# A change to a kernel

A Trainium2 kernel in raw Bass. Each change is traced through the code before it is run; then its result is given, and at the end why.

## The inputs

From the reference program:

~~~python
D_MODEL = 1024
BATCH = 1
SEQ = 256
DEPTH = 2
DEC_BATCH = 8
DEC_SEQ = 4
PAST_LEN = 2048
PAGE_SIZE = 128
MIX_WIDTH = D_MODEL
CONV_WIDTH = MIX_WIDTH // 2
CONV_K = 3
DN_HEADS = 4
DN_HEAD_DIM = (MIX_WIDTH - CONV_WIDTH) // DN_HEADS
DN_WIDTH = DN_HEADS * DN_HEAD_DIM
DN_CONV_K = 4
DN_CHUNK = 64
D_FF = 2816
N_EXPERTS = 8
TOP_K = 2
D_EXPERT = D_FF // 2
N_DENSE = (DEPTH + 1) // 2
N_MOE = DEPTH // 2
DEEPNORM_ALPHA = (2.0 * DEPTH) ** 0.25
DEEPNORM_BETA = (8.0 * DEPTH) ** -0.25
LN_EPS = 1e-5
RMS_EPS = 1e-6
OFF_CB = 0
OFF_CC = OFF_CB + CONV_WIDTH
OFF_CH = OFF_CC + CONV_WIDTH
OFF_QKV = OFF_CH + CONV_WIDTH
OFF_Z = OFF_QKV + 3 * DN_WIDTH
OFF_BETA = OFF_Z + DN_WIDTH
OFF_A = OFF_BETA + DN_HEADS
P_TOTAL = OFF_A + DN_HEADS
kernel_name = 'hymba_conv_gdn_deepnorm_adaln_step'
F32 = jnp.float32
_drawn_inputs = setup_inputs
def setup_inputs(seed: int = 0) -> dict:
    key = jax.random.key(seed)
    ks = jax.random.split(key, 32)
    nrm = jax.random.normal
    d = D_MODEL
    dt = jnp.exp(jax.random.uniform(ks[10], (DEPTH, DN_HEADS), F32, np.log(1e-3), np.log(1e-1)))
    return {
        'x_prompt': nrm(ks[0], (BATCH, SEQ, d), F32),
        'x_sample': nrm(ks[1], (DEC_BATCH, DEC_SEQ, d), F32),
        'state_conv': nrm(ks[2], (DEPTH, DEC_BATCH, CONV_K - 1, CONV_WIDTH), F32),
        'state_dn_conv': nrm(ks[3], (DEPTH, DEC_BATCH, DN_CONV_K - 1, 3 * DN_WIDTH), F32),
        'state_dn': 0.1 * nrm(ks[4], (DEPTH, DEC_BATCH, DN_HEADS, DN_HEAD_DIM, DN_HEAD_DIM), F32),
        'c_prompt': nrm(ks[5], (BATCH, d), F32),
        'c_sample': nrm(ks[6], (DEC_BATCH, d), F32),
        'w_in': nrm(ks[7], (DEPTH, d, P_TOTAL), F32) * d ** -0.5,
        'conv_w': nrm(ks[8], (DEPTH, CONV_K, CONV_WIDTH), F32) * CONV_K ** -0.5,
        'dn_conv_w': nrm(ks[9], (DEPTH, DN_CONV_K, 3 * DN_WIDTH), F32) * DN_CONV_K ** -0.5,
        'a_log': jnp.log(jax.random.uniform(ks[11], (DEPTH, DN_HEADS), F32, 1.0, 16.0)),
        'dt_bias': dt + jnp.log(-jnp.expm1(-dt)),
        'dn_norm_w': 1.0 + 0.02 * nrm(ks[12], (DEPTH, DN_HEAD_DIM), F32),
        'w_out': nrm(ks[13], (DEPTH, MIX_WIDTH, d), F32) * MIX_WIDTH ** -0.5 * DEEPNORM_BETA,
        'w_ada': nrm(ks[14], (DEPTH, d, 6 * d), F32) * d ** -0.5 * 0.2,
        'b_ada': 0.02 * nrm(ks[15], (DEPTH, 6 * d), F32),
        'ln_g': 1.0 + 0.02 * nrm(ks[16], (DEPTH, 2, d), F32),
        'ln_b': 0.02 * nrm(ks[17], (DEPTH, 2, d), F32),
        'w_ff_gate': nrm(ks[18], (N_DENSE, d, D_FF), F32) * d ** -0.5,
        'w_ff_up': nrm(ks[19], (N_DENSE, d, D_FF), F32) * d ** -0.5,
        'w_ff_down': nrm(ks[20], (N_DENSE, D_FF, d), F32) * D_FF ** -0.5 * DEEPNORM_BETA,
        'w_router': nrm(ks[21], (N_MOE, d, N_EXPERTS), F32) * d ** -0.5,
        'b_router': 0.01 * nrm(ks[22], (N_MOE, N_EXPERTS), F32),
        'w_exp_gate': nrm(ks[23], (N_MOE, N_EXPERTS, d, D_EXPERT), F32) * d ** -0.5,
        'w_exp_up': nrm(ks[24], (N_MOE, N_EXPERTS, d, D_EXPERT), F32) * d ** -0.5,
        'w_exp_down': nrm(ks[25], (N_MOE, N_EXPERTS, D_EXPERT, d), F32) * D_EXPERT ** -0.5 * DEEPNORM_BETA,
    }
def setup_inputs(seed=0):
    import zlib
    import numpy as np
    out = dict(_drawn_inputs(seed))
    spreads = {}
    factors = {'dn_norm_w': 7.359, 'b_router': 4.078}
    for name, (base, spread) in spreads.items():
        noise = np.random.default_rng([zlib.crc32(name.encode()), seed]).standard_normal(out[name].shape)
        drawn = base * np.exp(spread * noise) if base else spread * noise
        out[name] = jnp.asarray(drawn.astype(out[name].dtype))
    for name, factor in factors.items():
        out[name] = (out[name] * factor).astype(out[name].dtype)
    return out
~~~

## The kernel

This version passes the check below. Parts that the changes do not touch are left out, as marked.

~~~python
from contextlib import ExitStack
import concourse.bass as bass
from concourse import mybir
F32 = mybir.dt.float32
F32R = mybir.dt.float32r
ALU = mybir.AluOpType
ACT = mybir.ActivationFunctionType
AX_X = mybir.AxisListType.X
P = 128
D = 1024
KT = D // P
NP_ = 256
NSEQ = 8
NT = 4
NS = NSEQ * NT
N = NP_ + NS
DEPTH = 2
# ... lines 18 to 27 left out
FF = 2816
FT = FF // P
NE = 8
DX = FF // 2
XT = DX // P
QTR = KT // 2
# ... lines 34 to 36 left out
NU = 9
# ... lines 38 to 42 left out
W_IN = [('k', 8), ('k', 9), ('q', 6), ('q', 7), ('v', 10), ('v', 11),
        ('z', 12), ('z', 13), ('c', 2), ('h', 4), ('c', 3), ('h', 5), ('b', 0), ('b', 1)]
ADA_CB = 6 * D // 512
# ... lines 46 to 50 left out
XUP = 2 * XCB
# ... lines 52 to 58 left out
DENSE = 2
CAPS = [min(N, 2 * N // (r + 1)) for r in range(NE)]
CAPS = [c + c % 2 for c in CAPS]
SLOTS = []
# ... lines 63 to 106 left out
def boxes(i, w_):
    cs = columns(i, w_)
    wide = cs[0][1] - cs[0][0]
    last = cs[-1][1] - cs[-1][0]
    n_ = SLOTS[i][2]
# ... lines 112 to 129 left out
def ada_ends(l, c):
# ... lines 131 to 139 stand in the diff
            if ada:
                a = ada.pop(0)
                if last:
                    s.append(('adaT', *last.pop()))
                s.append(('ada', *a))
                if ada_ends(*a):
                    last.append(a)
    def flush():
        if last:
            s.append(('adaT', *last.pop()))
    def tile(l, m, t):
        s.append(('pt', l, m, t))
    for l in range(DEPTH):
# ... lines 153 to 160 left out
        fill = [(m, t) for m in range(6, 14) for t in range(2)]
# ... lines 162 to 173 left out
        def one(*names):
            for name in names:
                s.append((name, l))
# ... lines 177 to 184 stand in the diff
        tile(l, 0, 1)
# ... lines 186 to 246 left out
        more_ada()
        solve('X', 32)
# ... lines 249 to 257 stand in the diff
        if l == 0:
            filler(2)
# ... lines 260 to 265 stand in the diff
        s += [('wh', l, 0), ('wl', l, 0)]
# ... lines 267 to 282 left out
        if l == 0:
            more_ada()
# ... lines 285 to 303 stand in the diff
    assert not ada and not last
    return s
STEPS = steps_of()
# ... lines 307 to 310 left out
def banks_of(step):
    k = step[0]
    one = lambda *b: {x: 1 for x in b}
# ... lines 314 to 357 left out
    if k == 'c2':
        return one(7, 2, 3)
# ... lines 360 to 368 stand in the diff
    out = []
# ... lines 370 to 373 left out
        elif s[0] in ('pt', 'wo') and s[3] == 0:
# ... lines 375 to 379 left out
UP_CB = FF // 256
# ... lines 381 to 387 left out
SPLITS = []
for _s, (_n, _m, _a) in zip(STEPS, POS):
    if _s[0] == 'wo' and _s[3] == 0:
        SPLITS.append((_n, BLK))
# ... lines 392 to 397 stand in the diff
def half_of(m):
# ... lines 399 to 404 stand in the diff
    for _b, _k in banks_of(_s).items():
        _f[_b] += _k
    if _s[0] == 'c0':
# ... lines 408 to 413 stand in the diff
    return {(12, 1): 4, (13, 0): 3, (13, 1): 5}.get((m, t), (2, 3, 5)[(2 * (m - 8) + t - 1) % 3])
HOMES = [home_of(*x) for x in THREE]
LOADS = []
_f = [0] * 8
for _s, (_n, _m, _a) in zip(STEPS, POS):
# ... lines 419 to 440 left out
def rep(ap, at, n):
    a = ap.unsqueeze(at)
    shape = list(a.shape)
    shape[at] = n
    return a.broadcast_to(shape)
def program(nc, ins, outs, steps=None):
    steps = STEPS if steps is None else steps
    with ExitStack() as ctx:
# ... lines 449 to 451 left out
        def S(name):
            if name not in sems:
                sems[name] = ctx.enter_context(nc.semaphore(name))
            return sems[name]
        bank = [ctx.enter_context(nc.psum_tensor(f"bank{i}", [P, 512], F32)) for i in range(8)]
        full = [S(f"bank_full{i}") for i in range(8)]
        read = [S(f"bank_read{i}") for i in range(8)]
# ... lines 459 to 464 left out
        xT = sb("xT", [P, KT, N])
        UH = sb("UH", [P, KT, N], F32R)
# ... lines 467 to 469 left out
        UM = nc.alloc_sbuf_tensor_at("UM", [P, KT, N], F32, offset=um_at)
        ul_at = nc.sbuf_base - 4 * KT * N
        mod = sb("mod", [P, 2, 6 * KT, 1 + NSEQ])
        pT = sb("pT", [P, 3, P])
        ident = sb("ident", [P, P])
        ones = sb("ones", [P, P])
        tri = sb("tri", [P, P])
        eps = sb("eps", [P, 3])
# ... lines 478 to 499 left out
        base = nc.sbuf_base
        base = (base + 63) // 64 * 64
        limit = nc.sbuf_usable_end
        def at(name, off, shape, dt=F32):
            n = 1
            for x in shape[1:]:
                n *= x
            assert base + 4 * (off + n) <= limit, (name, base + 4 * (off + n) - limit)
            return nc.alloc_sbuf_tensor_at(name, shape, dt, offset=base + 4 * off)
        U = P * NU
# ... lines 510 to 514 left out
        T_O = o; o += U
        TT_O = o; o += U
# ... lines 517 to 522 left out
        QD_O = o; o += 4 * P
# ... lines 524 to 549 left out
        U32 = at("U32", T_O, [P, KT, N])
# ... lines 551 to 581 left out
        CIN = at("CIN", 3 * D + 3 * P, [1 + NSEQ, D])
        CSI = at("CSI", 3 * D + 3 * P + D, [1 + NSEQ, D])
# ... lines 584 to 590 stand in the diff
        UAB = at("UAB", TT_O + KT * N + 2 * N + 2 * NS, [P, 2, KT, 1 + NSEQ])
        XAB = at("XAB", TT_O + KT * N + 2 * N + 2 * NS + 2 * KT * (1 + NSEQ), [P, 2, KT])
# ... lines 593 to 596 left out
        WR = at("WR", QD_O, [P, KT, 32])
# ... lines 598 to 660 left out
        GSL = at_m("GSL", o, [P, len(SLOTS)]); o += len(SLOTS)
# ... lines 662 to 696 left out
        def _(sp):
# ... lines 698 to 710 left out
            def step(s, i, base):
# ... lines 712 to 786 left out
                elif k == 'moe':
                    wg, wu, wd = ins['w_exp_gate'], ins['w_exp_up'], ins['w_exp_down']
                    for g, (r, b, kk, w_) in enumerate(XG):
                        if g == 0:
                            sp.wait_ge(S("experts_ranked"), 1)
                        if b == 0:
                            eid = sp.value_load(EID[0:1, r:r + 1], min_val=0, max_val=NE - 1)
                        if g < RAW:
# ... lines 795 to 801 stand in the diff
                            src = (wg, wu)[b % 2][0, bass.ds(eid, 1), :, b // 2 * 256:b // 2 * 256 + w_]
# ... lines 803 to 818 left out
        def _(pool):
            count = [0]
            def then(ins_):
                count[0] += 1
                ins_.then_inc(S("pool_step"), 1)
                pool.wait_ge(S("pool_step"), count[0])
# ... lines 825 to 874 left out
            keep(v, [[NT, NSEQ]], NT - 1, -1)
# ... lines 876 to 881 stand in the diff
                    s4 = slice(4 * q, 4 * q + 4)
                    for h in range(H):
                        dec = EG[:, 4, h * NS:h * NS + NS].rearrange("p (s t) -> p s t", t=NT)[:, s4, NT - 1]
                        op = pool.tensor_tensor(SD[:, s4, h, :], SD[:, s4, h, :], rep(dec, 2, P), ALU.mult)
# ... lines 886 to 893 stand in the diff
                if base[b] + nth - 1 > 0:
                    pe.wait_ge(read[b], base[b] + nth - 1)
# ... lines 896 to 924 left out
            def rest_block(g):
# ... lines 926 to 933 left out
                if b < SUP:
                    ci, up, half = b // 4, b // 2 % 2, b % 2
                    x_, to = UG[:, 4 * half:4 * half + 4, SLOTS[i][1]:SLOTS[i][1] + n_], 2 * up + 1
                    first, last = half == 0, half == 1
# ... lines 938 to 944 left out
                else:
                    h, q = DOWN[b - SUP]
                    x_, to = HRX[:, 4 * q:4 * q + kk, P:P + n_], (5 if h else 7)
                    first, last = q == 0, q == 2
                    pe.wait_ge(S("rest_hx_made"), 3 * rs + q + 1)
                    if first and h == 0:
                        pe.wait_ge(S("y_scaled"), DENSE * XDB)
                        pe.wait_ge(S("sc_read"), 4 * rs)
# ... lines 953 to 955 left out
                for k in range(kk):
                    for q, (c0, c1) in enumerate(columns(i, w_)):
                        mm = pe.matmul(bank[to][n_ * q:n_ * q + n_, 0:c1 - c0], x_[:, k, :], w[:, k, c0:c1],
                                       start=first and k == 0, stop=last and k == kk - 1)
                mm.then_inc(S("rest_mm"), 1)
# ... lines 961 to 968 stand in the diff
# ... lines 969 to 974 left out
            def spin(b, c, n):
                for _ in range(n):
# ... lines 977 to 982 stand in the diff
# ... lines 983 to 987 left out
            def step(s, i, base):
# ... lines 989 to 1095 left out
                elif k in ('pt', 'pa'):
# ... lines 1097 to 1100 left out
                    late = ('pa', *s[1:]) in STEPS
# ... lines 1102 to 1108 left out
                elif k == 'wo':
# ... lines 1110 to 1117 left out
                    elif t == 0:
                        wh = hi[half_of(x)][:, :].rearrange("p (k n) -> p k n", k=KT)
                        wl = lo[half_of(x)][:, :].rearrange("p (k n) -> p k n", k=KT)
                        for ds in [W_LOW[0:6]] + [(d,) for d in W_LOW[6:]]:
                            for y in range(2):
                                if y == 1 and ds[0] == W_LOW[0]:
                                    fill(base, 1)
                                for d in ds:
                                    if y == 0:
                                        pe.wait_ge(S("w_split"), KT * l + W_LOW.index(d) + 1)
                                    mm = mm3(bank[y][:, 0:N], wh[:, d, y * P:y * P + P], wl[:, d, y * P:y * P + P],
# ... lines 1129 to 1139 stand in the diff
                    sum_rows(SQ if s[2] == 'k' else SQQ).then_inc(full[2], 1)
                elif k == 'sp':
# ... lines 1142 to 1322 left out
                elif k == 'on':
                    pe.wait_ge(S("o_squared"), l + 1)
                    fill(base, 2)
                    sum_rows(SQO).then_inc(full[2], 1)
                elif k == 'cs_out':
# ... lines 1328 to 1330 left out
                        mm = pe.transpose(bank[6][0:18, j * P:j * P + P], CSC[:, j, :], ident[:, :])
# ... lines 1332 to 1364 stand in the diff
                    def up_block(r, b, first):
                        name, v = lo_of(m + b)
                        pe.wait_ge(S(name), r * 6 + v)
                        pair = b % 2
                        c = b // 2
                        if not (first and c == 0):
                            pe.wait_ge(S("ffn_gate_read") if pair == 0 else S("ffn_up_read"), r * 3 + c)
                        if r == 0 and b == 0 and first:
                            s_ = half_of(m)
# ... lines 1374 to 1380 stand in the diff
                                        mm = mm3(bank[t][:, 0:N], wh[:, k, t * P:t * P + P], wl[:, k, t * P:t * P + P],
                                                 UH[:, k, :], UL[:, k, :], k == 0, k == KT - 1)
# ... lines 1383 to 1385 left out
                        mm.then_inc(S("ffn_mm"), 1)
# ... lines 1387 to 1394 left out
                    pe.wait_ge(S("ffn_gate_read"), UP_CB)
                    for r in range(0, 2):
                        for c in range(2):
                            for q in range(3):
# ... lines 1399 to 1402 left out
                                if q == 0:
                                    pe.wait_ge(S(f"down_read{c}"), r + 1)
# ... lines 1405 to 1414 stand in the diff
                    pe.matmul(bank[7][0:TT, 2 * P:P + WMAX], ones[:, 0:TT], tri[:, 0:WMAX - P], start=True, stop=False)
                    pe.matmul(bank[7][0:TT, 2 * P:P + WMAX], ones[:, 0:TT], ones[:, 0:WMAX - P], start=False,
# ... lines 1417 to 1426 left out
                        fill(base, b)
# ... lines 1428 to 1433 stand in the diff
                        if q == QTR - 1:
# ... lines 1435 to 1619 left out
                    for g in range(XFIRST[DENSE], NX):
# ... lines 1621 to 1652 left out
                        if rs > 0 and b in (0, 2, 4, 6):
                            pair = b // 2
# ... lines 1655 to 1677 left out
        def _(act):
            def got(base, b, nth=1):
                act.wait_ge(full[b], base[b] + nth)
# ... lines 1681 to 1684 left out
            def hi_part(m):
                n, cols = SPLITS[m]
                act.wait_ge(S(f"raw_full{n % RAW}"), 16 * (n // RAW + 1))
                act.activation(hi[half_of(m)][:, 0:cols], raw[:, n % RAW, 0:cols], ACT.Copy).then_inc(S("hi_made"), 1)
            def x_hi(g):
# ... lines 1690 to 1693 left out
                act.activation(hi_x[q][:, 0:XG[g][2] * XG[g][3]], x_raw(g), ACT.Copy).then_inc(S("x_hi_made"), 1)
# ... lines 1695 to 1697 left out
            def scale_x(ab):
                for d in range(KT):
# ... lines 1700 to 1705 stand in the diff
                b, = src_banks
                got(base, b)
                act.activation(dst, bank[b][:, 0:N], ACT.Ln, bias=eps[:, eps_col:eps_col + 1], scale=scale).then_inc(read[b], 1)
                act.wait_ge(read[b], base[b] + 1)
                act.activation(dst, dst, ACT.Exp, scale=-0.5).then_inc(S(name), 1)
            def step(s, i, base):
# ... lines 1712 to 1714 left out
                if k == 'start':
                    act.wait_ge(S("c_loaded"), 32)
                    act.activation(CSI[:, :], CIN[:, :], ACT.Silu).then_inc(S("c_silu"), 1)
                    for d in range(1, KT, 2):
                        got(base, d)
                        act.copy(xT[:, d, :], bank[d][:, 0:N]).then_inc(read[d], 1)
                    past_in(0)
                elif k == 'params':
                    act.wait_ge(S("par_made"), 1)
                    act.activation(par[:, 1, :, :], par[:, 1, :, :], ACT.Exp).then_inc(S("a_exp"), 1)
                elif k == 'ada':
                    if ada_ends(l, s[2]):
                        act.wait_ge(S("ada_used"), a + 2)
# ... lines 1728 to 1734 stand in the diff
                        if l == 1 and q == 0:
                            act.wait_ge(full[7], base[7] + 1)
                            act.copy(IOTA[:, :], bank[7][0:TT, P:P + WMAX]).then_inc(read[7], 1)
                elif k == 'xs':
                    act.wait_ge(S("u_made"), QTR * (2 * l + 1))
                    if l == 0:
                        act.activation(xT[:, :, :], xT[:, :, :], ACT.Copy, scale=ALPHA).then_inc(S("x_scaled"), 1)
# ... lines 1742 to 1764 left out
                elif k == 'ts':
# ... lines 1766 to 1779 left out
                    act.activation(home[HOMES[j]][:, :, :], src, ACT.Copy).then_inc(S("tile_hi"), 1)
                elif k == 'og':
# ... lines 1782 to 1788 stand in the diff
                        what, blk_ = W_IN[s[2]]
                        if what == 'b' and (blk_, t) != (0, 1):
                            act.wait_ge(read[b], base[b] + 1)
                            act.activation(WIH[:, blk_ * 2 + t, :], CH[:, blk_ * 2 + t, 0:N], ACT.Copy).then_inc(S("w_hi"), 1)
# ... lines 1793 to 1852 left out
                elif k == 'tokk' or k == 'tokv':
# ... lines 1854 to 1856 left out
                    for q, b in enumerate((2, 3, 6) if k == 'tokk' else (7, 2, 3)):
                        got(base, b)
                        for x, u in enumerate([4 * q + y for y in range(4)] if q < 2 else [8]):
                            mm = act.activation(dst[:, u, :], bank[b][:, x * P:x * P + P], ACT.Copy,
                                                scale=small[:, sc + u:sc + u + 1])
# ... lines 1862 to 1891 left out
                elif k == 'cs_out':
                    got(base, 6)
                    act.copy(NSC[:, :], bank[6][0:18, :]).then_inc(read[6], 1)
                    act.wait_ge(read[6], base[6] + 1)
# ... lines 1896 to 1917 stand in the diff
                        hb = m + b + 2
                        act.wait_ge(S(f"raw_full{(n + b + 2) % RAW}"), r * 16 + 16 * ((n + b + 2) // RAW + 1))
                        act.activation(hi[half_of(hb)][:, :], raw[:, (n + b + 2) % RAW, :], ACT.Copy).then_inc(S("hi_made"), 1)
# ... lines 1921 to 1927 left out
                        else:
                            act.wait_ge(S("hf_made"), c + 1)
                            act.activation(HH[:, bass.ds(c * 2, 2), :], HF[:, :, :], ACT.Copy).then_inc(S("hh_made"), 1)
# ... lines 1931 to 1937 left out
                    for b in range(2 * UP_CB, FFN_BLOCKS):
# ... lines 1939 to 1944 stand in the diff
                    def ut_hi(x):
# ... lines 1946 to 1951 left out
                    act.activation(PR[:, :, :], PR[:, :, :], ACT.Exp).then_inc(S("router_exp"), 1)
# ... lines 1953 to 1992 left out
                    for g in range(XFIRST[DENSE], NX):
# ... lines 1994 to 2028 left out
                        if r == NE - 2 and b in (2, 4, 6, 8):
# ... lines 2030 to 2033 left out
                            else:
                                n_ = CAPS[NE - 1]
                                act.activation(G7[0:n_, (j - 2) * 512:(j - 1) * 512], bank[3][0:n_, :], ACT.Copy,
                                               scale=GSL[0:n_, len(SLOTS) - 1:len(SLOTS)]).then_inc(read[3], 1)
# ... lines 2038 to 2071 left out
        def _(dve):
            count = [0]
            count_u = [0]
            def then(ins_):
                count[0] += 1
                ins_.then_inc(S("dve_step"), 1)
                dve.wait_ge(S("dve_step"), count[0])
            def got(base, b, nth=1):
                dve.wait_ge(full[b], base[b] + nth)
# ... lines 2081 to 2083 left out
            def add_scaled(src, d, l, g, tmp):
                gate = mod[:, l, g * KT + d, :]
                dve.scalar_tensor_tensor(xT[:, d, 0:NP_], src[:, 0:NP_], gate[:, 0:1], xT[:, d, 0:NP_],
                                         ALU.mult, ALU.add)
                then(dve.tensor_tensor(tmp.rearrange("p (s t) -> p s t", s=NSEQ),
# ... lines 2089 to 2101 stand in the diff
                dve.tensor_tensor(v, v, rep(add[:, d, 1:], 3, NT), ALU.add).then_inc(S("u_made"), 1)
            def u_low(l, q):
                dve.wait_ge(S("uh_made"), QTR * l + q + 1)
                v = slice(2 * q, 2 * q + 2)
                dve.tensor_tensor(UL[:, v, :], U32[:, v, :], UH[:, v, :].bitcast(F32), ALU.subtract).then_inc(S("u_split"), 1)
            def w_low(l, d, x):
                dve.wait_ge(S("w_hi"), KT * l + W_HI.index(d) + 1)
                dve.tensor_tensor(WIL[:, d, :], x, WIH[:, d, :].bitcast(F32), ALU.subtract).then_inc(S("w_split"), 1)
            def low(n, m, r, b):
                s_ = half_of(m + b)
                cols = BLK if b < 2 * UP_CB else DOWN_K[(b - 2 * UP_CB) % 3] * 256
                dve.wait_ge(S("hi_made"), r * 6 + (m + b + 1))
                dve.tensor_tensor(lo[s_][:, 0:cols], raw[:, (n + b) % RAW, 0:cols],
                                  hi[s_][:, 0:cols].bitcast(F32), ALU.subtract).then_inc(S("lo_made"), 1)
# ... lines 2116 to 2120 left out
            def step(s, i, base):
# ... lines 2122 to 2146 left out
                elif k == 'adaT':
                    c = s[2]
                    got(base, 5)
                    for x in range(2 if paired(l, c) else 4):
# ... lines 2151 to 2156 left out
                        bias = rep(pT[:, 0, l * 48 + d0:l * 48 + d0 + 4], 2, 9)
# ... lines 2158 to 2195 left out
                elif k in ('pt', 'wo'):
                    t = s[3]
# ... lines 2198 to 2203 stand in the diff
                        last = add_scaled(bank[b], 2 * s[2] + t, l, 2, WTM[:, t, :])
                        last.then_inc(read[b], 1)
                        if s[2] == 3 and t == 1:
                            dve.wait_ge(read[b], base[b] + 1)
                            dve.nop().then_inc(S("x_added"), 1)
                    else:
                        what, blk_ = W_IN[s[2]]
# ... lines 2211 to 2467 left out
                elif k == 'wc':
# ... lines 2469 to 2486 stand in the diff
                    dve.wait_ge(read[5], base[5])
                    l2, s2 = (which + 1) // 2, (which + 1) % 2
                    sh, sc = (3 * KT, 4 * KT) if s2 else (0, KT)
# ... lines 2490 to 2499 stand in the diff
                        if l == 1:
                            dve.wait_ge(S("sd_stored"), 32)
# ... lines 2502 to 2519 stand in the diff
                    dve.wait_ge(S("sd_stored"), 16)
                    dve.wait_ge(S("sp_stored"), 16)
                    def finish(r, c):
                        j = r * 3 + c
                        low(n, m, r, 2 * c + 2)
                        dve.wait_ge(S("ffn_mm"), r * 6 + (2 * c + 2))
# ... lines 2526 to 2537 left out
                    for c in range(2):
                        dve.nop().then_inc(S(f"down_read{c}"), 1)
# ... lines 2540 to 2546 left out
                    for cb in range(4):
# ... lines 2548 to 2556 stand in the diff
                elif k == 'moe':
# ... lines 2558 to 2779 left out
~~~

## The check

Each version is built for the chip and then run in the instruction-level simulator with its race detector on. The run must end, and the outputs must be finite and agree with the reference within bounds. A version can fail by a data race, a semaphore race, a deadlock, NaN or inf, wrong values, a read of memory that it has not written, or a refusal by the build. The simulator fills memory that was never written with NaN and refuses most reads of bytes that still belong to an earlier tile.

## Change 1, to the kernel above

~~~diff
--- before.py
+++ after.py
@@ -131,9 +131,7 @@
     return c % 2 == 1 if paired(l, c) else c % 4 == 3
 def steps_of():
     s = [('start',), ('params',)]
-    early = [(0, c) for c in range(ADA_CB)] + [(1, c) for c in range(4)]
-    late = [(1, c) for c in range(4, ADA_CB)]
-    ada = list(early)
+    ada = [(l, c) for l in range(DEPTH) for c in range(ADA_CB)]
     last = []
     def more_ada(n=1):
         for _ in range(n):
@@ -177,8 +175,6 @@
         if l > 0:
             one('st_in')
         s.append(('u', l, 0))
-        if l > 0:
-            more_ada()
         one('st_cp', 'ba')
         tile(l, 0, 0)
         one('ba2')
@@ -249,9 +245,12 @@
         one('v8')
         filler()
         solve('Y', 32)
-        more_ada()
+        if l == 0:
+            more_ada()
         solve('X', 64)
         filler()
+        if l == 0:
+            more_ada()
         solve('Y', 64)
         filler()
         one('tokv')
@@ -260,6 +259,8 @@
         filler()
         one('wt')
         filler()
+        if l == 0:
+            more_ada()
         one('c0')
         filler()
         one('c1')
@@ -285,19 +286,15 @@
         s += [('su', l, 1), ('sm', l, 1), ('wo', l, 2, 0), ('sa', l, 1), ('wo', l, 2, 1)]
         more_ada()
         one('sd_out')
-        s += [('wo', l, 3, 0), ('wo', l, 3, 1)]
-        s.append(('lnm', l, 0))
-        more_ada()
-        s.append(('lnv', l, 0))
+        s.append(('wo', l, 3, 0))
         flush()
+        s += [('wo', l, 3, 1), ('lnm', l, 0)]
+        if l == 0:
+            more_ada(2)
         s += [('nu', l, 0), ('u', l, 1)]
         if l == 0:
             s += [('ffn', l), ('lnm', l, 1)]
             more_ada()
-            s.append(('lnv', l, 1))
-            flush()
-            assert not ada
-            ada += late
             s.append(('nu', l, 1))
         else:
             s += [('moe', l)]
@@ -360,9 +357,7 @@
     if k == 'su':
         return one(2, 3, 6, 7)
     if k == 'lnm':
-        return one(6)
-    if k == 'lnv':
-        return one(7)
+        return one(6, 7)
     return {}
 def positions():
     n = m = a = 0
@@ -392,6 +387,16 @@
     if _s[0] == 'ffn':
         SPLITS += [(_n + _b, BLK) for _b in range(2 * UP_CB)]
         SPLITS += [(_n + 2 * UP_CB + _b, DOWN_K[_b % 3] * 256) for _b in range(12)]
+NORM_POOL = (1, 2)
+DVE_DOES = ("uab", "mean", "var", "centre0", "centre1", "scale0", "centre3", "scale3")
+POOL_DOES = ("sum", "sum_squares", "centre2", "scale1", "scale2")
+ACT_DOES = ("mean_squared", "log")
+def norm_count(does, which, what):
+    return len(does) * which + does.index(what) + 1
+def normed(which, q):
+    if q in NORM_POOL:
+        return "norm_pool", norm_count(POOL_DOES, which, f"scale{q}")
+    return "norm_dve", norm_count(DVE_DOES, which, f"scale{q}")
 F0 = next(p[1] for t, p in zip(STEPS, POS) if t[0] == 'ffn')
 def lo_of(m):
     return "lo_made", m + 1
@@ -399,6 +404,7 @@
     return (m + 1) % SPLIT
 THREE = [s[1:] for s in STEPS if s[0] == 'ts']
 TILE_FULL = {}
+ADDED = {}
 C0_FULL = []
 _f = [0] * 8
 for _s in STEPS:
@@ -408,6 +414,8 @@
         C0_FULL.append(_f[3])
     if _s[0] == 'pt':
         TILE_FULL[_s[1:]] = _f[_s[3]]
+    if _s[0] == 'wo':
+        ADDED[_s[1:]] = _f[_s[3]]
 def home_of(l, m, t):
     if (m, t) < (8, 1):
         return t
@@ -584,7 +592,9 @@
         ROW = at("ROW", 3 * D + 3 * P + 2 * D, [1, 16])
         PBR = at("PBR", 3 * D + 3 * P + 2 * D + 16, [P, 2, 2, H])
         PTM = at("PTM", 3 * D + 3 * P + 2 * D + 32, [P, 4, H])
-        XSQ = at("XSQ", TT_O, [P, KT, N])
+        XSQ = nc.alloc_sbuf_tensor_at("XSQ", [P, KT, N], F32, offset=ul_at)
+        XSUM = at("XSUM", 2 * FT * N, [P, 2, N])
+        MSQ = at("MSQ", TT_O + KT * N + 2 * N + 2 * NS + 2 * KT * (2 + NSEQ), [P, N])
         LNM = at("LNM", TT_O + KT * N, [P, N])
         LNR = at("LNR", TT_O + KT * N + N, [P, N])
         WTM = at("WTM", TT_O + KT * N + 2 * N, [P, 2, NS])
@@ -795,7 +805,7 @@
                             name, v = slot_freed(g)
                             sp.wait_ge(S(name), v)
                         elif g < XRAW:
-                            sp.wait_ge(S("x_added"), 3)
+                            sp.wait_ge(S("x_added"), 4)
                         else:
                             sp.wait_ge(S("x_mm"), g - XRAW + 1)
                         if r < DENSE and b < XUP:
@@ -876,6 +886,28 @@
             then(pool.memset(eps[:, 0:1], LN_EPS))
             then(pool.memset(eps[:, 1:2], RMS_EPS))
             pool.memset(eps[:, 2:3], 1.0).then_inc(S("consts_made"), 1)
+            def sum_pair(which, q):
+                for x, src in enumerate((xT, XSQ)):
+                    if x == 1:
+                        pool.wait_ge(S("x_squared"), 5 * which + q + 1)
+                    for d in ((2 * q, 2 * q + 1) if q else (1,)):
+                        op = pool.tensor_tensor(XSUM[:, x, :], src[:, 0, :] if d == 1 else XSUM[:, x, :], src[:, d, :], ALU.add)
+                        if d < 5:
+                            then(op)
+                    if q == 2:
+                        op.then_inc(S("norm_pool"), 1)
+            def norm_part(which):
+                c2, (a, b) = 2, NORM_POOL
+                pool.wait_ge(S("norm_dve"), norm_count(DVE_DOES, which, "mean"))
+                v = xT[:, 2 * c2:2 * c2 + 2, :]
+                pool.tensor_tensor(v, v, rep(LNM[:, :], 1, 2), ALU.subtract).then_inc(S("norm_pool"), 1)
+                pool.wait_ge(S("ln_rstd"), which + 1)
+                pool.wait_ge(S("norm_dve"), norm_count(DVE_DOES, which, "centre1"))
+                v = xT[:, 2 * a:2 * a + 2, :]
+                pool.tensor_tensor(v, v, rep(LNR[:, :], 1, 2), ALU.mult).then_inc(S("norm_pool"), 1)
+                pool.wait_ge(S("norm_pool"), norm_count(POOL_DOES, which, "centre2"))
+                v = xT[:, 2 * b:2 * b + 2, :]
+                pool.tensor_tensor(v, v, rep(LNR[:, :], 1, 2), ALU.mult).then_inc(S("norm_pool"), 1)
             for l in range(DEPTH):
                 pool.wait_ge(full[3], C0_FULL[l])
                 for q in range(2):
@@ -886,8 +918,18 @@
                     op.then_inc(S("sd_decayed"), 1)
                 pool.wait_ge(S("o_squared"), l + 1)
                 pool.tensor_tensor(OT[:, :, :], OT[:, :, :], Z[:, :, :], ALU.mult).then_inc(S("o_z"), 1)
-            pool.wait_ge(S("o_squared"), DEPTH)
-            pool.memset(WR[:, :, :], 0.0).then_inc(S("router_cleared"), 1)
+                if l == DEPTH - 1:
+                    pool.memset(WR[:, :, :], 0.0).then_inc(S("router_cleared"), 1)
+                for q in range(3):
+                    pool.wait_ge(read[0], ADDED[l, q, 0])
+                    pool.wait_ge(read[1], ADDED[l, q, 1])
+                    sum_pair(2 * l, q)
+                norm_part(2 * l)
+                if l == 0:
+                    for q in range(3):
+                        pool.wait_ge(S(f"down_read{q % 2}"), q // 2 + 2)
+                        sum_pair(1, q)
+                    norm_part(1)
         @block.tensor
         def _(pe):
             def fill(base, b, nth=1):
@@ -961,8 +1003,8 @@
             def rest_due(g):
                 if g + REST_AHEAD in REST:
                     rest_block(g + REST_AHEAD)
-            def mean_part(d):
-                return pe.matmul(bank[6][:, 0:N], ones[:, :], xT[:, d, :], start=(d == 0), stop=(d == KT - 1))
+            def sum_part(x, src, first=False, last=False):
+                return pe.matmul(bank[6 + x][:, 0:N], ones[:, :], src, start=first, stop=last)
             def turn_past(l, base):
                 pe.wait_ge(S("past_loaded"), 32 * (l + 1))
                 fill(base, 6)
@@ -977,6 +1019,8 @@
                     pe.matmul(bank[b][:, c:c + P], ones[:, :], ident[:, :], start=True, stop=True)
             def ba_pair(l, q):
                 pe.wait_ge(S("u_made"), QTR * 2 * l + q + 1)
+                if l > 0 and q > 0:
+                    pe.wait_ge(S("u_wide"), 3 * (2 * l - 1) + q)
                 for d in (2 * q, 2 * q + 1):
                     mm = pe.matmul(bank[7][32 * (d % 4):32 * (d % 4) + 32, 0:N], wba[:, l, d, :], UM[:, d, :],
                                    start=(d < 4), stop=(d >= 4))
@@ -1129,11 +1173,6 @@
                                              WIH[:, d, :], WIL[:, d, :], d == W_LOW[0], d == W_LOW[-1])
                                 if ds[-1] == W_LOW[-1]:
                                     mm.then_inc(full[y], 1)
-                    if s[2] == 3:
-                        if t == 0:
-                            fill(base, 6)
-                        for d in (range(4), range(4, 6))[t]:
-                            mean_part(d)
                 elif k == 'ss':
                     pe.wait_ge(S("squared"), 2 * H * l + H * (1 if s[2] == 'k' else 2))
                     fill(base, 2)
@@ -1332,33 +1371,22 @@
                     mm.then_inc(full[6], 1)
                 elif k == 'lnm':
                     which = 2 * l + s[2]
+                    fill(base, 6)
+                    fill(base, 7)
+                    if s[2] == 1:
+                        pe.wait_ge(S("x_added"), 2)
+                    for x in range(2):
+                        pe.wait_ge(S("norm_pool"), norm_count(POOL_DOES, which, ("sum", "sum_squares")[x]))
+                        sum_part(x, XSUM[:, x, :], first=True)
                     if s[2] == 0:
-                        pe.wait_ge(S("x_added"), which + 1)
-                        parts = (6, 7)
-                    elif l % 2 == 0:
-                        pe.wait_ge(S("down_read0"), 3)
-                        mean_part(4)
-                        mean_part(5)
-                        pe.wait_ge(S("x_added"), which + 1)
-                        parts = (6, 7)
-                    else:
-                        for pair in range(4):
-                            pe.wait_ge(S("sc_read"), 4 * (NE - DENSE - 1) + pair + 1)
-                            if pair < 3:
-                                mean_part(2 * pair)
-                                mean_part(2 * pair + 1)
-                        parts = (6, 7)
-                    for d in parts:
-                        mm = mean_part(d)
-                    mm.then_inc(full[6], 1)
-                elif k == 'lnv':
-                    which = 2 * l + s[2]
-                    fill(base, 7)
-                    for d in range(KT):
-                        if d % 2 == 0:
-                            pe.wait_ge(S("x_squared"), QTR * which + d // 2 + 1)
-                        mm = pe.matmul(bank[7][:, 0:N], ones[:, :], XSQ[:, d, :], start=(d == 0), stop=(d == KT - 1))
-                    mm.then_inc(full[7], 1)
+                        pe.wait_ge(read[0], base[0])
+                    sum_part(0, xT[:, 6, :])
+                    pe.wait_ge(S("x_squared"), 5 * which + 4)
+                    sum_part(1, XSQ[:, 6, :])
+                    pe.wait_ge(S("x_added"), (1, 3, 4)[which])
+                    sum_part(0, xT[:, 7, :], last=True).then_inc(full[6], 1)
+                    pe.wait_ge(S("x_squared"), 5 * which + 5)
+                    sum_part(1, XSQ[:, 7, :], last=True).then_inc(full[7], 1)
                 elif k == 'ffn':
                     for b in (0, 1, 2, 3, *DOWN_BANKS[1]):
                         fill(base, b)
@@ -1374,7 +1402,7 @@
                             wh = hi[s_][:, :].rearrange("p (k n) -> p k n", k=KT)
                             wl = lo[s_][:, :].rearrange("p (k n) -> p k n", k=KT)
                             for q in range(QTR):
-                                spin(3, 0, 17 if q == 0 else 3)
+                                spin(3, 0, 5 if q == 0 else 1)
                                 pe.wait_ge(S("u_split"), QTR * l + q + 1)
                                 for t in range(2):
                                     for k in (2 * q, 2 * q + 1):
@@ -1405,10 +1433,9 @@
                                 for t in range(2):
                                     mm = tiles(None, DOWN_BANKS[c][t], t, m2 + b, DOWN_K[q], HH[:, 8 * q:8 * q + DOWN_K[q], :],
                                                HL[:, 8 * q:8 * q + DOWN_K[q], :], start=(q == 0), stop=(q == 2))
+                                    if (r, c, q, t) == (1, 1, 2, 0):
+                                        mm.then_inc(S("down6_made"), 1)
                                 mm.then_inc(S("ffn_mm"), 1)
-                            if r == 1:
-                                mean_part(2 * c)
-                                mean_part(2 * c + 1)
                 elif k == 'moe':
                     fill(base, 7)
                     pe.matmul(bank[7][0:TT, P:2 * P], ones[:, 0:TT], tri[:, :], start=True, stop=True)
@@ -1428,6 +1455,8 @@
                     for q in range(QTR):
                         spin(5, 0, 11 if q == 0 else 3)
                         pe.wait_ge(S("u_made"), QTR * (2 * l + 1) + q + 1)
+                        if q > 0:
+                            pe.wait_ge(S("u_wide"), 3 * 2 * l + q)
                         for d in (2 * q, 2 * q + 1):
                             mm = pe.matmul(bank[6][32 * (d % 4):32 * (d % 4) + 32, 0:N], WR[:, d, :], U32[:, d, :],
                                            start=(d < 4), stop=(d >= 4))
@@ -1700,6 +1729,8 @@
                     op = act.activation(xT[:, d, :], xT[:, d, :], ACT.Identity, bias=ab[:, 1, d:d + 1],
                                         scale=ab[:, 0, d:d + 1])
                 op.then_inc(S("x_scaled"), 1)
+            def squares(d, n_):
+                act.activation(XSQ[:, d:d + n_, :], xT[:, d:d + n_, :], ACT.Square).then_inc(S("x_squared"), 1)
             def exps():
                 act.preload_act_table_set("natural_log_exp_and_others")
             def rsqrt(dst, src_banks, base, scale, eps_col, name):
@@ -1728,7 +1759,34 @@
                         if base[5] > 0:
                             act.wait_ge(full[5], base[5])
                         act.copy(adas[:, :], bank[4][:, :]).then_inc(read[4], 1)
-                elif k == 'u' and s[2] == 1:
+                elif k == 'nu':
+                    which = 2 * l + s[2]
+                    U_ = U32 if s[2] == 0 else UM
+                    act.wait_ge(S("norm_dve"), norm_count(DVE_DOES, which, "uab"))
+                    for q in range(QTR):
+                        act.wait_ge(S(normed(which, q)[0]), normed(which, q)[1])
+                        ds = (2 * q, 2 * q + 1)
+                        if q > 0:
+                            for d in ds:
+                                op = act.activation(U_[:, d, 0:NP_], xT[:, d, 0:NP_], ACT.Identity,
+                                                    bias=UAB[:, 1, d, 0:1], scale=UAB[:, 0, d, 0:1])
+                            op.then_inc(S("u_wide"), 1)
+                        if which == 0:
+                            if q == 0:
+                                for d in ds:
+                                    act.activation(UH[:, d, 0:NP_], xT[:, d, 0:NP_], ACT.Identity,
+                                                   bias=UAB[:, 1, d, 0:1], scale=UAB[:, 0, d, 0:1])
+                                act.wait_ge(S("u_made"), QTR * (which + 1) + q + 1)
+                                act.activation(UH[:, 0:2, NP_:N], U_[:, 0:2, NP_:N], ACT.Copy).then_inc(S("uh_made"), 1)
+                            else:
+                                act.wait_ge(S("u_made"), QTR * (which + 1) + q + 1)
+                                act.wait_ge(S("u_wide"), 3 * which + q)
+                                act.activation(UH[:, 2 * q:2 * q + 2, :], U_[:, 2 * q:2 * q + 2, :],
+                                               ACT.Copy).then_inc(S("uh_made"), 1)
+                            if q == 1:
+                                hi_part(m + 1)
+                elif k == 'u' and s == ('u', 1, 1):
+                    act.wait_ge(S("u_wide"), 3 * (2 * l + 1))
                     for q in range(QTR):
                         act.wait_ge(S("u_made"), QTR * (2 * l + 1) + q + 1)
                         act.activation(UH[:, 2 * q:2 * q + 2, :], U32[:, 2 * q:2 * q + 2, :], ACT.Copy).then_inc(S("uh_made"), 1)
@@ -1782,7 +1840,16 @@
                     for h in range(H):
                         act.wait_ge(read[(2, 3, 6, 7)[h]], base[(2, 3, 6, 7)[h]])
                         act.activation(WIH[:, CT + h, :], OT[:, h, :], ACT.Copy).then_inc(S("w_hi"), 1)
-                elif k in ('pt', 'wo'):
+                elif k == 'wo':
+                    if s[2] > 0 and s[3] == 0:
+                        if s == ('wo', 0, 3, 0):
+                            act.wait_ge(full[1], base[1])
+                            act.wait_ge(S("nst_stored"), 64)
+                            hi_part(m + 1)
+                        for b in (0, 1):
+                            act.wait_ge(read[b], base[b])
+                        squares(2 * s[2] - 2, 2)
+                elif k == 'pt':
                     t = s[3]
                     b = t
                     if k == 'pt':
@@ -1896,22 +1963,22 @@
                     store(outs[2][l, 0], NSC[0:2, :], "nsc_stored")
                     store(outs[5][l].rearrange("s k c -> (s k) c"), NSC[2:18, :], "nsc_stored")
                 elif k == 'lnm':
+                    which = 2 * l + s[2]
                     if s[2] == 0:
-                        for b in (0, 1):
-                            act.wait_ge(full[b], base[b])
-                        if l == 0:
-                            act.wait_ge(S("nst_stored"), 64)
-                            hi_part(m)
-                    elif l + 1 < DEPTH:
+                        act.wait_ge(read[0], base[0])
+                    else:
+                        act.wait_ge(S("x_added"), 2)
+                    squares(6, 1)
+                    act.wait_ge(S("x_added"), (1, 3, 4)[which])
+                    squares(7, 1)
+                    got(base, 6)
+                    act.activation(MSQ[:, :], bank[6][:, 0:N], ACT.Square, scale=1.0 / D).then_inc(S("norm_act"), 1)
+                    act.wait_ge(S("norm_dve"), norm_count(DVE_DOES, which, "var"))
+                    act.activation(LNR[:, :], LNR[:, :], ACT.Ln, bias=eps[:, 0:1]).then_inc(S("norm_act"), 1)
+                    act.wait_ge(S("norm_act"), norm_count(ACT_DOES, which, "log"))
+                    act.activation(LNR[:, :], LNR[:, :], ACT.Exp, scale=-0.5).then_inc(S("ln_rstd"), 1)
+                    if s[2] == 1:
                         past_in(l + 1)
-                    exps()
-                    for q in range(QTR):
-                        act.wait_ge(S("x_centred"), QTR * (2 * l + s[2]) + q + 1)
-                        act.activation(XSQ[:, 2 * q:2 * q + 2, :], xT[:, 2 * q:2 * q + 2, :], ACT.Square).then_inc(S("x_squared"), 1)
-                elif k == 'lnv':
-                    rsqrt(LNR[:, :], (7,), base, 1.0 / D, 0, "ln_rstd")
-                    if s == ('lnv', 0, 0):
-                        hi_part(m + 1)
                 elif k == 'ffn':
                     def after(r, b):
                         act.wait_ge(S("ffn_mm"), r * 6 + (b + 1))
@@ -1939,6 +2006,13 @@
                         act.wait_ge(S("ffn_mm"), b + 1)
                         if m + b + 2 < splits:
                             hi_part(m + b + 2)
+                        x = b - 2 * UP_CB
+                        if x == 0:
+                            exps()
+                        if x in (3, 6, 9):
+                            q = x // 3 - 1
+                            act.wait_ge(S(f"down_read{q % 2}"), q // 2 + 2)
+                            squares(2 * q, 2)
                 elif k == 'moe':
                     act.wait_ge(S("logits_made"), 1)
                     act.copy(pb[:, 0:N], bank[6][:, 0:N]).then_inc(S("logits_copied"), 1)
@@ -2089,13 +2163,16 @@
                                        src[:, NP_:N].rearrange("p (s t) -> p s t", s=NSEQ),
                                        rep(gate[:, 1:], 2, NT), ALU.mult))
                 return dve.tensor_tensor(xT[:, d, NP_:N], tmp, xT[:, d, NP_:N], ALU.add)
-            def make_u(U, fac, add, q):
+            def centre(q):
+                v = xT[:, 2 * q:2 * q + 2, :]
+                dve.tensor_tensor(v, v, rep(LNM[:, :], 1, 2), ALU.subtract).then_inc(S("norm_dve"), 1)
+            def make_u(U, fac, add, q, wide=True):
                 d = slice(2 * q, 2 * q + 2)
                 v = U[:, d, NP_:N].rearrange("p k (s t) -> p k s t", s=NSEQ)
                 xs = xT[:, d, NP_:N].rearrange("p k (s t) -> p k s t", s=NSEQ)
                 dve.tensor_tensor(v, xs, rep(fac[:, d, 1:], 3, NT), ALU.mult).then_inc(S("u_scaled"), 1)
                 count_u[0] += 1
-                for d_ in (2 * q, 2 * q + 1):
+                for d_ in (2 * q, 2 * q + 1) if wide else ():
                     dve.tensor_scalar(U[:, d_, 0:NP_], xT[:, d_, 0:NP_], fac[:, d_, 0:1], add[:, d_, 0:1],
                                       ALU.mult, ALU.add)
                 dve.wait_ge(S("u_scaled"), count_u[0])
@@ -2198,6 +2275,8 @@
                     b = t
                     if k == 'wo':
                         dve.wait_ge(read[5], base[5])
+                        if s == ('wo', 0, 3, 0):
+                            low(SPLITS[m + 1][0], m + 1, 0, 0)
                         got(base, b)
                         if s[2] == 0 and t == 0:
                             dve.wait_ge(S("x_scaled"), 2 * l + 1)
@@ -2469,18 +2548,6 @@
                     dve.wait_ge(read[1], base[1])
                     w_low(l, CT - 1, CH[:, CT - 1, 0:N])
                 elif k == 'lnm':
-                    got(base, 6)
-                    dve.tensor_scalar(LNM[:, :], bank[6][:, 0:N], 1.0 / D, None, ALU.mult).then_inc(read[6], 1)
-                    dve.wait_ge(read[6], base[6] + 1)
-                    for q in range(QTR):
-                        v = xT[:, 2 * q:2 * q + 2, :]
-                        dve.tensor_tensor(v, v, rep(LNM[:, :], 1, 2), ALU.subtract).then_inc(S("x_centred"), 1)
-                    dve.wait_ge(S("x_centred"), QTR * (2 * l + s[2] + 1))
-                elif k == 'lnv':
-                    if s[2] == 0:
-                        if l == 0:
-                            low(SPLITS[m][0], m, 0, 0)
-                elif k == 'nu':
                     which = 2 * l + s[2]
                     o_ = which * KT
                     g_, b_ = pT[:, 1, o_:o_ + KT], pT[:, 1, 32 + o_:32 + o_ + KT]
@@ -2490,10 +2557,26 @@
                     sc_ = mod[:, l2, sc:sc + KT, :]
                     dve.tensor_tensor(UAB[:, 0, :, :], sc_, rep(g_, 2, 1 + NSEQ), ALU.mult)
                     then(dve.tensor_tensor(UAB[:, 1, :, :], sc_, rep(b_, 2, 1 + NSEQ), ALU.mult))
-                    dve.tensor_tensor(UAB[:, 1, :, :], UAB[:, 1, :, :], mod[:, l2, sh:sh + KT, :], ALU.add)
+                    dve.tensor_tensor(UAB[:, 1, :, :], UAB[:, 1, :, :], mod[:, l2, sh:sh + KT, :], ALU.add).then_inc(S("norm_dve"), 1)
                     xab = XAB if s2 else XAM
                     dve.tensor_scalar(xab[:, 0, :], g_, ALPHA, None, ALU.mult)
                     dve.tensor_scalar(xab[:, 1, :], b_, ALPHA, None, ALU.mult)
+                    got(base, 6)
+                    dve.tensor_scalar(LNM[:, :], bank[6][:, 0:N], 1.0 / D, None, ALU.mult).then_inc(S("norm_dve"), 1)
+                    got(base, 7)
+                    dve.wait_ge(S("norm_act"), norm_count(ACT_DOES, which, "mean_squared"))
+                    dve.scalar_tensor_tensor(LNR[:, :], bank[7][:, 0:N], 1.0 / D, MSQ[:, :], ALU.mult,
+                                             ALU.subtract).then_inc(S("norm_dve"), 1)
+                    dve.wait_ge(S("norm_dve"), norm_count(DVE_DOES, which, "mean"))
+                    for q in (0, 1):
+                        centre(q)
+                    dve.nop().then_inc(read[6], 1)
+                    dve.wait_ge(S("norm_dve"), norm_count(DVE_DOES, which, "var"))
+                    dve.nop().then_inc(read[7], 1)
+                elif k == 'nu':
+                    which = 2 * l + s[2]
+                    s2 = (which + 1) % 2
+                    dve.wait_ge(S("norm_dve"), norm_count(DVE_DOES, which, "centre1"))
                     dve.wait_ge(S("ln_rstd"), which + 1)
                     if s2 == 1:
                         dve.wait_ge(S("nsc_stored"), 32 * (l + 1))
@@ -2502,18 +2585,19 @@
                             dve.wait_ge(S("sp_stored"), 32)
                     def scale(q):
                         v = xT[:, 2 * q:2 * q + 2, :]
-                        dve.tensor_tensor(v, v, rep(LNR[:, :], 1, 2), ALU.mult).then_inc(S("x_scaled_ln"), 1)
+                        dve.tensor_tensor(v, v, rep(LNR[:, :], 1, 2), ALU.mult).then_inc(S("norm_dve"), 1)
+                    U_ = UM if s2 == 0 else U32
                     scale(0)
                     for q in range(QTR):
-                        if which == 0 and q > 0:
-                            scale(q)
-                            u_low(l, q - 1)
-                        elif which > 0 and q + 1 < QTR:
-                            scale(q + 1)
-                        dve.wait_ge(S("x_scaled_ln"), QTR * which + q + 1)
-                        make_u(UM if s2 == 0 else U32, UAB[:, 0, :, :], UAB[:, 1, :, :], q)
-                    if which == 0:
-                        u_low(l, QTR - 1)
+                        dve.wait_ge(S(normed(which, q)[0]), normed(which, q)[1])
+                        make_u(U_, UAB[:, 0, :, :], UAB[:, 1, :, :], q, wide=(q == 0))
+                        if q == 1:
+                            centre(3)
+                        if which == 0:
+                            u_low(l, q)
+                        if q == 1:
+                            dve.wait_ge(S("norm_dve"), norm_count(DVE_DOES, which, "centre3"))
+                            scale(3)
                     if which == 0:
                         low(SPLITS[m][0], m, 0, 1)
                 elif k == 'ffn':
@@ -2548,9 +2632,16 @@
                         for b in range(2 * UP_CB + 3 * cb + 1, min(2 * UP_CB + 3 * cb + 4, FFN_BLOCKS)):
                             if b > 2 * UP_CB + 1:
                                 low(n, m, 0, b)
-                        dve.wait_ge(S("ffn_mm"), 2 * UP_CB + 3 * cb + 3)
+                        if cb == 3:
+                            dve.wait_ge(S("down6_made"), 1)
+                        else:
+                            dve.wait_ge(S("ffn_mm"), 2 * UP_CB + 3 * cb + 3)
                         for t in range(2):
+                            if (cb, t) == (3, 1):
+                                dve.wait_ge(S("ffn_mm"), 2 * UP_CB + 3 * cb + 3)
                             last = add_scaled(bank[DOWN_BANKS[cb % 2][t]], 2 * cb + t, l, 5, WTM2[:, t, :])
+                            if (cb, t) == (3, 0):
+                                last.then_inc(S("x_added"), 1)
                         last.then_inc(S(f"down_read{cb % 2}"), 1)
                     dve.wait_ge(S("down_read1"), 3)
                     dve.nop().then_inc(S("x_added"), 1)
~~~

### Trace

1. Hunks in order.
   - `steps_of`: one `ada` list of 24; `more_ada` calls moved; `lnv` dropped; `flush` moved before `('wo', l, 3, 1)`.
   - `banks_of`: `lnm` takes banks 6 and 7.
   - Constants: order lists, `norm_count`, `normed`, `ADDED`.
   - Memory: `XSQ` to `ul_at`, new `XSUM` and `MSQ`.
   - SP: `x_added` 3 to 4.
   - Pool: `sum_pair`, `norm_part`, and `WR` memset moved.
   - PE: `sum_part`, `u_wide` waits, new `lnm`, shorter spins, `down6_made`.
   - ACT: `squares`, `nu`, narrowed `u`, `wo`, `lnm`, ffn squares.
   - DVE: `centre`, `make_u(wide)`, early `low`, `lnm`, `nu`, split last add.

2. Does the ada list drain? Layer 0 gains two calls before `lnm` and one more after it. Layer 1 loses three. If the old 16+8 split was consumed exactly, layer 0 now consumes 19 and layer 1 five, total 24. Before `lnm(0,0)` that gives 16: all of layer 0 and (1,0..3). The early `uab` of norm 1 reads shift and scale of layer 1, chunks 0 to 3, already flushed. Some calls lie in unprinted lines, but the arithmetic agrees with `assert not ada and not last`.

3. `norm_dve` order. DVE issues uab, mean, var, centre0, centre1, scale0, centre3, scale3: eight, matching `DVE_DOES`. Pool issues sum, sum_squares (q == 2, x = 0 and 1), centre2, scale1, scale2: five, matching. ACT: MSQ, log: two. Each semaphore has one incrementing engine.

4. `x_squared`: squares(0,2), (2,2), (4,2), (6,1), (7,1) make five per norm. Pool waits `5*which+q+1`, PE waits +4 and +5. Norm 1 gets its first three at x = 3, 6, 9. `(1, 3, 4)[which]` would fail at which = 3, but no `lnm` step follows `('moe', l)`, so this index is never taken.

5. `x_added`: 1 after wo of layer 0, 2 after (cb,t) = (3,0), 3 at ffn end, 4 after wo of layer 1. SP's 4 and the PE/ACT values 1, 2, 3, 4 agree. `down_read` starts at 1 from the nops; Pool's `q // 2 + 2` gives 2, 2, 3, the adds of cb 0, 1, 2.

6. Are xT tiles centred while still being read? DVE `centre0` is issued after `got(base, 7)`. `full[7]` follows PE's sum of `XSQ[:, 7, :]`, hence all squares and both Pool sums. Pool's centre2 waits for mean, which follows `full[6]` and Pool's own sums. It writes chunks 4 and 5 only, whose squares Pool had waited for. Ordered.

7. Pool sums: each accumulating add with d < 5 goes through `then`, so `XSUM` is read back only after a completion wait. The add at d = 5 signals `norm_pool`, on which PE waits. All operands are SBUF, legal for GpSimd. `ADDED[l, q, 0]` is recorded after the bank loop, so it includes that wo's read.

8. The nu handshake, which = 0. DVE: scale0, `make_u(0)`, `u_low(0)` waits `uh_made` 1. ACT: waits scale0, writes UH prompt columns, waits `u_made` 5, copies the tail, increments `uh_made`. q = 1: Pool's scale1 needs `ln_rstd` and centre1, both issued earlier. DVE makes the tail, issues centre3, and `u_low(1)` waits ACT, which waits its own `u_wide` 1 and `u_made` 6. Then scale3, and q = 3 closes on it. No cycle. UH rounded from a separately computed value differs slightly, yet UL is U32 minus UH, so the sum remains U32.

9. Does ACT write U32 over a buffer still being stored? DVE waits `nsc_stored` before scale(0), and ACT's q = 0 turn waits for scale0 before any wide write. Closed. PE's `ba_pair` at l = 1 waits `u_wide` 3+q, and the router waits 6+q, matching three per norm.

10. Early split: at `('wo', 0, 3, 0)` ACT waits `full[1]` at base, so wo 2 has finished with that half, then `hi_part(m + 1)`. DVE's `low(..., m + 1, 0, 0)` waits `hi_made >= m + 2`. Next, nu's `hi_part(m + 1)` and `low(..., 0, 1)` continue in order. The stores behind `nst_stored` are not fully printed; the wait is kept, only earlier.

11. `down6_made`: incremented on the last t = 0 matmul; DVE reads that bank while PE writes the other. `lnm(0,1)` then opens bank 7 after `x_added` 2, before the t = 1 add is known read. Should `DOWN_BANKS[1][1]` be 7, this would clobber it. The tuple is not printed; old code kept bank 6 for means, and banks 4, 5, 7 remain. This stays open.

12. Placement. `XSUM` begins at 2*22*288 = 12672 floats, just past two FT*N buffers. `MSQ` starts at TT_O+3104 and ends at TT_O+3392, below three units (3456), directly after `XAB`. `XSQ` over `ul_at` appears to reuse UL: the pt readers precede wo, ffn up matmuls precede x = 3 through `ffn_mm`, and `u_low` follows `full[7]`. The allocation line itself is left out, as are other occupants of unit 11 during wo.

13. Bank 6 has two readers: ACT `Square` from `bank[6]` and DVE `tensor_scalar` from `bank[6]`, each after only `full[6]`. The Trainium skill's PSUM page says ScalarE and VectorE reads of one bank and quadrant at once collide on hardware. No byte is written by either, and both finish before `read[6]`: DVE waits `mean_squared`, and its own mean. Whether the simulator's detector counts two reads is not shown. A conflict verdict would rest here.

14. Reuse across norms: `LNR` and `LNM` are rewritten only after DVE has waited for Pool's scale2 in the previous nu. `UAB` at `lnm(0,1)` is written after DVE waited for the last `ffn_mm`, so it cannot strike live down operands.

15. Weighing: every count and handshake printed closes, with no certain failure. The riskiest access is the paired read of bank 6, unordered between ACT and DVE but read-only, closed for later writers by `dve.wait_ge(S("norm_act"), ...)` before `read[6]`. Next are bank 7 in `lnm(0,1)` and the `XSUM`/`XSQ` aliases. The forecast is a narrow pass, with a race as the likeliest alternative.

Verdict before the run: it passes the check (chance of passing: 60 in 100).

### Result

The version failed with a data race.

~~~text
PsumBankConflict: PSUM bank conflict (core 0): Activation READ(bank6) and the earlier DVE READ(bank6) both use PSUM bank 6, partitions 0-31, and nothing orders them: the earlier instruction is DVE instruction #340 and engine Activation is only synchronized with DVE instructions through #334.
Prior Instruction I-13188 : DVE TensorScalarPtr wait:S[bank_full6]>=27 out=[dt.float32@LNM_111_set:[[288, 128], [1, 288]]] in=[dt.float32@bank6_set:[[512, 128], [1, 288]], 0.0009765625] op0=AluOpType.mult reverse0=False op1=AluOpType.bypass reverse1=False apply_transpose=False is_tensor_scalar_addr=False is_scalar_tensor_tensor=False is_tensor_tensor_scan=False negate_second_output=False  update:S[norm_dve]++1
Current Instruction I-11145 : ACT Activation wait:S[bank_full6]>=27 out=[dt.float32@MSQ_110_set:[[288, 128], [1, 288]]] in=[dt.float32@bank6_set:[[512, 128], [1, 288]], 0, 0.0009765625, 0] func=ActivationFunctionType.Square  update:S[norm_act]++1
~~~

## Trying a fix

Step 13 found it: DVE #340 writes `LNM` from bank6 and ACT writes `MSQ` from it, both on `bank_full6` >= 27, while Activation knows DVE only through #334. A repair can order the reads; ACT waiting for "mean" does so, and DVE already waits for "mean_squared" later.

~~~diff
--- before.py
+++ after.py
@@ -1973,4 +1973,5 @@
                     squares(7, 1)
                     got(base, 6)
+                    act.wait_ge(S("norm_dve"), norm_count(DVE_DOES, which, "mean"))
                     act.activation(MSQ[:, :], bank[6][:, 0:N], ACT.Square, scale=1.0 / D).then_inc(S("norm_act"), 1)
                     act.wait_ge(S("norm_dve"), norm_count(DVE_DOES, which, "var"))
~~~

ACT now reads bank 6 only after the DVE mean has finished. DVE issues that mean before it waits for `mean_squared`, so no cycle forms, and no count changes. `read[6]` still follows both reads. The `var` increment follows the new wait through `norm_act`. The remaining risk is a hidden fault: bank 7 in `lnm` of the first feed-forward if it is a down bank, or the new places of `XSQ`, `XSUM` and `MSQ`. Chance of passing: 77 in 100.

The patched version passed the check.

The run confirms that a wait for `"mean"` removes the conflict in the simulator; nothing was run on a chip. The patch cures the fault: ACT reads bank 6 only once DVE has finished with it. It gives up the overlap of the two reads, which had to go, and keeps the rest of the change. Squaring `LNM` after the same wait would leave bank 6 a single compute reader.

## Why change 1 failed

The rule is that of the Trainium skill's PSUM page: two engines may not access one bank and quadrant at the same time, reads against reads included. Before the change DVE alone read bank 6 in `lnm`, and ACT took its squares from `xT` after `x_centred`.

On a chip the fault would do harm. That page measured overlapping ScalarE and VectorE reads raising `PSUM_COLLISION`, with mostly wrong data in the colliding reads.

The trace in hindsight. Step 13 found the exact pair, then dropped it with "Whether the simulator's detector counts two reads is not shown". Step 15 called the access "read-only" and closed it "for later writers". Protecting later writers says nothing about two simultaneous readers, so its "no certain failure" was false. The rule was already quoted in step 13, and it should have decided the verdict.

Step 11 left open whether bank 7 is opened before the last add reads it. The patched version keeps that order: `sum_part(x, XSUM[:, x, :], first=True)` for bank 7 still needs no wait for `x_added` 3. It passed, so the last add of `ffn` likely reads another bank; `DOWN_BANKS` is not printed.

To carry over. When a change gives a PSUM bank and quadrant a second reader, or any second access, on another engine, look for a wait or a chain of waits that orders the two accesses themselves; a shared wait on the producer does not, and reading only is no excuse on ScalarE and VectorE.
